# A change to a kernel

A Trainium2 kernel in Tile. Each change is traced through the code before it is run; then its result is given, and at the end why.

## The reference

~~~python
import jax, jax.numpy as jnp
from jax import lax
import numpy as np
D_MODEL = 1024
BATCH = 1
SEQ = 1024
DEPTH = 1
HEAD_DIM = 128
HEADS_PER_GROUP = 4
DILATION_GROUPS = ((128, 1), (512, 4), (2048, 16))
N_GROUPS = 3
ATT_WIDTH = HEADS_PER_GROUP * HEAD_DIM
QKV_WIDTH = N_GROUPS * ATT_WIDTH
BAND_BLOCK = 128
LRU_WIDTH = D_MODEL
LRU_BLOCKS = 16
LRU_BLOCK_DIM = LRU_WIDTH // LRU_BLOCKS
CONV_WIDTH = 4
LRU_C = 8.0
N_BRANCHES = 2
NORM_EPS = 1e-6
NEG_INF = -1e30
SPLIT_SIZES = (QKV_WIDTH, QKV_WIDTH, QKV_WIDTH, ATT_WIDTH, LRU_WIDTH, LRU_WIDTH, N_BRANCHES * D_MODEL)
IN_WIDTH = 3 * QKV_WIDTH + ATT_WIDTH + 2 * LRU_WIDTH + N_BRANCHES * D_MODEL
kernel_name = "hybrid_dilated_attn_rglru_block"
def rms_norm(x, gain):
    xf = x.astype(jnp.float32)
    y = xf * lax.rsqrt(jnp.mean(xf * xf, axis=-1, keepdims=True) + NORM_EPS)
    return (y * gain.astype(jnp.float32)).astype(x.dtype)
def dilated_window_group(q, k, v, window, dilation):
    B, S, H, Dh = q.shape
    span = window // dilation
    L = S // dilation
    n_blk = -(-L // BAND_BLOCK)
    Lp = n_blk * BAND_BLOCK
    def to_sub(t):
        t = t.astype(jnp.float32).reshape(B, L, dilation, H, Dh).transpose(0, 2, 1, 3, 4)
        return jnp.pad(t, ((0, 0), (0, 0), (0, Lp - L), (0, 0), (0, 0)))
    def band(t):
        t = jnp.pad(to_sub(t), ((0, 0), (0, 0), (BAND_BLOCK, 0), (0, 0), (0, 0)))
        t = t.reshape(B, dilation, n_blk + 1, BAND_BLOCK, H, Dh)
        return jnp.concatenate([t[:, :, :-1], t[:, :, 1:]], axis=3)
    qs = to_sub(q).reshape(B, dilation, n_blk, BAND_BLOCK, H, Dh)
    kb = band(k)
    vb = band(v)
    s = jnp.einsum('brnqhd,brnkhd->brnhqk', qs, kb) * (Dh ** -0.5)
    qi = jnp.arange(BAND_BLOCK)[:, None] + BAND_BLOCK
    ki = jnp.arange(2 * BAND_BLOCK)[None, :]
    dist = qi - ki
    key_pos = jnp.arange(n_blk)[:, None, None] * BAND_BLOCK + ki[None] - BAND_BLOCK
    valid = (dist >= 0) & (dist <= span) & (key_pos >= 0)
    s = jnp.where(valid[None, None, :, None], s, NEG_INF)
    m = jnp.max(s, axis=-1)
    p = jnp.exp(s - m[..., None])
    l = jnp.sum(p, axis=-1)
    m = jnp.swapaxes(m, -1, -2)
    l = jnp.swapaxes(l, -1, -2)
    o = jnp.einsum('brnhqk,brnkhd->brnqhd', p, vb) / l[..., None]
    def from_sub(t):
        t = t.reshape((B, dilation, Lp) + t.shape[4:])[:, :, :L]
        t = jnp.swapaxes(t, 1, 2)
        return t.reshape((B, S) + t.shape[3:])
    return from_sub(o), from_sub(m), from_sub(l)
def dilated_attention(q, k, v):
    B, S, _ = q.shape
    shp = (B, S, N_GROUPS, HEADS_PER_GROUP, HEAD_DIM)
    qg, kg, vg = q.reshape(shp), k.reshape(shp), v.reshape(shp)
    outs, maxes, dens = [], [], []
    for g, (window, dilation) in enumerate(DILATION_GROUPS):
        o, m, l = dilated_window_group(qg[:, :, g], kg[:, :, g], vg[:, :, g], window, dilation)
        outs.append(o)
        maxes.append(m)
        dens.append(l)
    o = jnp.stack(outs, 0)
    m = jnp.stack(maxes, 0)
    l = jnp.stack(dens, 0)
    wgt = l * jnp.exp(m - jnp.max(m, axis=0, keepdims=True))
    o = jnp.sum(wgt[..., None] * o, axis=0) / jnp.sum(wgt, axis=0)[..., None]
    return o.reshape(B, S, ATT_WIDTH).astype(q.dtype)
def causal_depthwise_conv(u, w, b):
    S = u.shape[1]
    up = jnp.pad(u, ((0, 0), (CONV_WIDTH - 1, 0), (0, 0)))
    y = b
    for j in range(CONV_WIDTH):
        y = y + up[:, CONV_WIDTH - 1 - j: CONV_WIDTH - 1 - j + S] * w[j]
    return y
def rg_lru(u, w_rg, b_rg, w_ig, b_ig, lru_lambda):
    B, S, _ = u.shape
    uf = u.astype(jnp.float32)
    ub = uf.reshape(B, S, LRU_BLOCKS, LRU_BLOCK_DIM)
    r = jax.nn.sigmoid(jnp.einsum('bshi,hij->bshj', ub, w_rg.astype(jnp.float32)).reshape(B, S, LRU_WIDTH) + b_rg.astype(jnp.float32))
    i = jax.nn.sigmoid(jnp.einsum('bshi,hij->bshj', ub, w_ig.astype(jnp.float32)).reshape(B, S, LRU_WIDTH) + b_ig.astype(jnp.float32))
    log_a = -LRU_C * r * jax.nn.softplus(-lru_lambda.astype(jnp.float32))
    a = jnp.exp(log_a)
    xin = jnp.sqrt(-jnp.expm1(2.0 * log_a)) * (i * uf)
    def combine(left, right):
        a1, b1 = left
        a2, b2 = right
        return a1 * a2, a2 * b1 + b2
    _, h = lax.associative_scan(combine, (a, xin), axis=1)
    return h.astype(u.dtype)
def hybrid_layer(x, c, w_mod, b_mod, g_pre, w_in, conv_w, conv_b, w_rg, b_rg, w_ig, b_ig,
                 lru_lambda, w_pa, w_pb, w_o, g_post):
    mod = jax.nn.silu(c) @ w_mod + b_mod
    shift, scale, gate = jnp.split(mod[:, None, :], 3, axis=-1)
    h = rms_norm(x, g_pre) * (1 + scale) + shift
    proj = h @ w_in
    split_at = [int(v) for v in np.cumsum(SPLIT_SIZES)[:-1]]
    q, k, v, g_att, u, g_lru, merge = jnp.split(proj, split_at, axis=-1)
    y_a = (dilated_attention(q, k, v) * jax.nn.silu(g_att)) @ w_pa
    u = causal_depthwise_conv(u, conv_w, conv_b)
    y_b = (rg_lru(u, w_rg, b_rg, w_ig, b_ig, lru_lambda) * jax.nn.silu(g_lru)) @ w_pb
    gate_a, gate_b = jnp.split(jax.nn.sigmoid(merge), N_BRANCHES, axis=-1)
    out = (gate_a * y_a + gate_b * y_b) @ w_o
    return x + gate * rms_norm(out, g_post)
def setup_inputs(seed: int = 0) -> dict:
    key = jax.random.key(seed)
    ks = jax.random.split(key, 20)
    f32 = jnp.float32
    nrm = lambda k, shape, s: jax.random.normal(k, shape, f32) * s
    u = jax.random.uniform(ks[13], (DEPTH, LRU_WIDTH), f32, 0.9, 0.999)
    a_base = u ** (1.0 / LRU_C)
    lru_lambda = jnp.log(a_base) - jnp.log1p(-a_base)
    return {
        "x": nrm(ks[0], (BATCH, SEQ, D_MODEL), 1.0),
        "c": nrm(ks[1], (BATCH, D_MODEL), 1.0),
        "w_mod": nrm(ks[2], (DEPTH, D_MODEL, 3 * D_MODEL), 0.5 * D_MODEL ** -0.5),
        "b_mod": nrm(ks[3], (DEPTH, 3 * D_MODEL), 0.01),
        "g_pre": 1.0 + nrm(ks[4], (DEPTH, D_MODEL), 0.05),
        "w_in": nrm(ks[5], (DEPTH, D_MODEL, IN_WIDTH), D_MODEL ** -0.5),
        "conv_w": nrm(ks[6], (DEPTH, CONV_WIDTH, LRU_WIDTH), CONV_WIDTH ** -0.5),
        "conv_b": nrm(ks[7], (DEPTH, LRU_WIDTH), 0.01),
        "w_rg": nrm(ks[8], (DEPTH, LRU_BLOCKS, LRU_BLOCK_DIM, LRU_BLOCK_DIM), LRU_BLOCK_DIM ** -0.5),
        "b_rg": nrm(ks[9], (DEPTH, LRU_WIDTH), 0.01),
        "w_ig": nrm(ks[10], (DEPTH, LRU_BLOCKS, LRU_BLOCK_DIM, LRU_BLOCK_DIM), LRU_BLOCK_DIM ** -0.5),
        "b_ig": nrm(ks[11], (DEPTH, LRU_WIDTH), 0.01),
        "lru_lambda": lru_lambda,
        "w_pa": nrm(ks[14], (DEPTH, ATT_WIDTH, D_MODEL), ATT_WIDTH ** -0.5),
        "w_pb": nrm(ks[15], (DEPTH, LRU_WIDTH, D_MODEL), LRU_WIDTH ** -0.5),
        "w_o": nrm(ks[16], (DEPTH, D_MODEL, D_MODEL), D_MODEL ** -0.5),
        "g_post": 1.0 + nrm(ks[17], (DEPTH, D_MODEL), 0.05),
    }
def reference(x, c, w_mod, b_mod, g_pre, w_in, conv_w, conv_b, w_rg, b_rg, w_ig, b_ig,
              lru_lambda, w_pa, w_pb, w_o, g_post):
    for layer in range(DEPTH):
        x = hybrid_layer(x, c, w_mod[layer], b_mod[layer], g_pre[layer], w_in[layer],
                         conv_w[layer], conv_b[layer], w_rg[layer], b_rg[layer],
                         w_ig[layer], b_ig[layer], lru_lambda[layer], w_pa[layer],
                         w_pb[layer], w_o[layer], g_post[layer])
    return x
_drawn_inputs = setup_inputs
def setup_inputs(seed=0):
    import zlib
    import numpy as np
    out = dict(_drawn_inputs(seed))
    spreads = {}
    factors = {'b_mod': 4.248,
     'g_pre': 3.398,
     'conv_b': 6.839,
     'b_rg': 64.0,
     'b_ig': 58.432,
     'g_post': 4.083}
    for name, (base, spread) in spreads.items():
        noise = np.random.default_rng([zlib.crc32(name.encode()), seed]).standard_normal(out[name].shape)
        drawn = base * np.exp(spread * noise) if base else spread * noise
        out[name] = __import__('jax').numpy.asarray(drawn.astype(out[name].dtype))
    for name, factor in factors.items():
        out[name] = (out[name] * factor).astype(out[name].dtype)
    return out
~~~

## The kernel

This version passes the check below. Parts that the changes do not touch are left out, as marked.

~~~python
from contextlib import ExitStack
import concourse.bass as bass
import concourse.tile as tile
from concourse import mybir
from concourse._compat import with_exitstack
F32 = mybir.dt.float32
F32R = mybir.dt.float32r
AF = mybir.ActivationFunctionType
OP = mybir.AluOpType
PSUM = bass.MemoryType.PSUM
DRAM = bass.MemoryType.DRAM
P = 128
S = 1024
D = 1024
KC = D // P
NG = 3
NH = 4
HALF = 512
STRIDE = (1, 4, 8)
RSCALE = float(P) ** -0.5
EPS = 1e-6
NEG = -1e30
C_C, C_BMOD, C_GPRE, C_CW, C_CB, C_BR, C_BI, C_LAM, C_GPOST = 0, 8, 32, 40, 72, 80, 88, 96, 104
N_COLS = 112
K_ID, K_M01, K_M2 = 0, 128, 384
N_CONST = 512
NBIG = 33
NHALF = 24
AHEAD = 4
NW = AHEAD + 1
GM, GK = 2, 3
PAHEAD = 3
BANKS = {"pj": 3, "s": 1, "t": 2, "o": 2}
NSTART = 3
NWM = 5
NM, NS = 32, 64
WARM = (0, 0, 3, 3, 4, 4, 4, 5)
GORDER = (2, 0, 1)
@with_exitstack
def hybrid_kernel(ctx: ExitStack, tc: tile.TileContext, xT, x, cols, wmod, wmodg, wst, wb, wv, wg, wpa, wpb, wo, cst, out):
    nc = tc.nc
    V, A, T, G = nc.vector, nc.scalar, nc.tensor, nc.gpsimd
    const = ctx.enter_context(tc.tile_pool(name="const", bufs=1))
    big = ctx.enter_context(tc.tile_pool(name="big", bufs=NBIG))
    wp = ctx.enter_context(tc.tile_pool(name="wp", bufs=4))
    ps = ctx.enter_context(tc.tile_pool(name="ps", bufs=2, space=PSUM))
    dram = ctx.enter_context(tc.tile_pool(name="dram", bufs=2, space=DRAM))
    phase = ctx.enter_context(ExitStack())
    work = phase.enter_context(tc.tile_pool(name="wm", bufs=NWM))
    n_names = [0]
    def nm(s):
        n_names[0] += 1
        return f"{s}_{n_names[0]}"
    def bigt(s, dt=F32, shape=(P, S)):
        return big.tile(list(shape), dt, tag="big", name=nm(s))
    def pst(tag):
        return ps.tile([P, HALF], F32, tag=tag, name=nm(tag), bufs=BANKS[tag])
    def f(ap):
        return ap.bitcast(F32)
    def col(base, i):
        return cl[:, base + i:base + i + 1]
    def rawt(shape=(P, KC, P)):
        return wp.tile(list(shape), F32, tag="wraw", name=nm("wraw"))
    def wpair(shape=(P, 4, P)):
        return [wp.tile(list(shape), F32R, tag=tg, name=nm(tg), bufs=NW) for tg in ("whi", "wlo")]
    def do_split(hi, lo, raw):
        A.copy(hi, raw)
        V.tensor_sub(lo, raw, f(hi))
    def pool_split(hi, lo, raw, eng=A.copy):
        eng(hi, raw)
        G.tensor_sub(lo, raw, f(hi))
    def rsqrt_newton(v, n, pool, tag):
        r = pool.tile([P, n], F32, tag=tag + "r", name=nm(tag + "r"))
        s = pool.tile([P, n], F32, tag=tag + "s", name=nm(tag + "s"))
# ... lines 75 to 86 left out
    cl = const.tile([P, N_COLS], F32, name="cl")
    nc.sync.dma_start(cl, cols)
    wms, wsr = [], []
    def load_mod(kc, halves=(0, 1)):
        if 0 in halves:
            wms.append(work.tile([P, KC, 2 * P], F32, tag="wm", name=nm("wm")))
        for i in halves:
            nc.sync.dma_start(wms[kc][:, 4 * i:4 * i + 4], wmod[kc, :, 4 * i:4 * i + 4])
    def load_ws(kc):
        ws = rawt((P, NSTART * P))
        nc.sync.dma_start(ws, wst[kc])
        wsr.append(ws)
# ... lines 99 to 105 left out
    ident = const.tile([P, P], F32, name="ident")
    nc.sync.dma_start(ident, cst[:, K_ID:K_ID + P])
    masks = const.tile([P, N_CONST - P], F32, name="masks")
    ones = const.tile([P, 1], F32, name="ones")
    V.memset(ones, 1.0)
    def mcol(n):
        return mod[0][:, NM * n:NM * n + 1]
    def wide(c, n):
        return c.to_broadcast([P, n])
    sc = const.tile([P, KC], F32, name="sc")
    A.activation(sc, cl[:, C_C:C_C + KC], AF.Sigmoid)
    V.tensor_mul(sc, sc, cl[:, C_C:C_C + KC])
    bm1 = const.tile([P, KC], F32, name="bm1")
    V.tensor_scalar(bm1, cl[:, C_BMOD + KC:C_BMOD + 2 * KC], 1.0, None, op0=OP.add)
    one = const.tile([P, 1], F32, name="one")
    A.activation(one, ones, AF.Sqrt)
    scol = const.tile([P, KC], F32, name="scol")
    shcol = const.tile([P, KC], F32, name="shcol")
    acc_mod, hhi, hlo, wsp = {}, [], [], []
    mod = []
    NA, NV = 4, 6
    def mod_p(kc, ks, first=False, last=False):
        for k in ks:
            for i in range(2):
                n = 2 * kc + i
                T.matmul(mod[0][:, NM * n:NM * n + NM], lhsT=wms[kc][:, k, i * P:(i + 1) * P], rhs=wide(sc[:, k:k + 1], NM),
                         start=first and k == ks[0] and i == 0, stop=last and k == ks[-1], skip_group_check=True)
    def mod_a(kc):
        for k in range(NA):
            A.activation(wms[kc][:, k], wms[kc][:, k], AF.Copy, scale=sc[:, k:k + 1])
    def mod_g(kc):
        w = wms[kc]
        G.tensor_add(w[:, 0:2], w[:, 0:2], w[:, 2:4])
        G.tensor_add(w[:, 0], w[:, 0], w[:, 1])
    def mod_v(kc):
        w = wms[kc]
        for k in range(NA, NV):
            V.scalar_tensor_tensor(w[:, 0], w[:, k], sc[:, k:k + 1], w[:, 0], op0=OP.mult, op1=OP.add)
    def mod_t(kc):
        mod_p(kc, range(NV, KC), True)
        for i in range(2):
            n = 2 * kc + i
            T.matmul(mod[0][:, NM * n:NM * n + NM], lhsT=wms[kc][:, 0, i * P:(i + 1) * P], rhs=wide(ones, NM),
                     start=False, stop=True, skip_group_check=True)
    def mod_c(kc):
        V.tensor_scalar(shcol[:, kc:kc + 1], mcol(2 * kc), col(C_BMOD, kc), None, op0=OP.add)
        V.tensor_scalar(scol[:, kc:kc + 1], mcol(2 * kc + 1), bm1[:, kc:kc + 1], col(C_GPRE, kc),
                        op0=OP.add, op1=OP.mult)
    def split_ws(kc):
        ws = wsr[kc]
        whi, wlo = wpair((P, NSTART * P))
        A.copy(whi, ws)
        G.tensor_sub(wlo, ws, f(whi))
        wsp.append((whi, wlo))
    def h_x(kc):
        for th, r in enumerate(rsps if kc == 0 else (rsb, rsps[1])):
            x_ = xt[kc][:, HS[th]]
            V.scalar_tensor_tensor(x_, x_, scol[:, kc:kc + 1], r, op0=OP.mult, op1=OP.mult)
    def h_hi(kc, c=slice(0, S)):
        if len(hhi) == kc:
            hhi.append(bigt("hhi", F32R))
        A.activation(hhi[kc][:, c], xt[kc][:, c], AF.Identity, bias=shcol[:, kc:kc + 1])
    def h_lo(kc):
        hlo.append(bigt("hlo", F32R))
        V.scalar_tensor_tensor(hlo[kc], xt[kc], shcol[:, kc:kc + 1], f(hhi[kc]), op0=OP.add, op1=OP.subtract)
    def mm_start(kc, passes):
        whi, wlo = wsp[kc]
        for n in passes:
            w, h = (wlo if n == 1 else whi), (hlo if n == 2 else hhi)[kc]
            for i in range(NSTART):
                for th in range(2):
                    T.matmul(acc[i][th], lhsT=w[:, i * P:(i + 1) * P], rhs=h[:, th * HALF:(th + 1) * HALF],
                             start=(kc == 0 and n == 0), stop=(kc == KC - 1 and n == 2))
    HS = [slice(0, HALF), slice(HALF, S)]
# ... lines 180 to 195 left out
    def sums(sq, first):
        for tb in range(8):
            T.matmul(ssq[:, NS * tb:NS * tb + NS], lhsT=sq[:, tb * P:(tb + 1) * P], rhs=wide(ones, NS), start=(first and tb == 0),
                     stop=not first, skip_group_check=True)
    sums(sqs[0], True)
    sums(sqs[-1], False)
    var = const.tile([P, 8], F32, name="var")
# ... lines 203 to 210 left out
    for tb in range(8):
        T.transpose(rsps[tb // 4][:, tb % 4 * P:(tb % 4 + 1) * P], rs[:, tb:tb + 1].to_broadcast([P, P]), ident)
    rsb = work.tile([P, HALF], F32, tag="rsb", name="rsb", bufs=1)
# ... lines 214 to 247 left out
    z = const.tile([P, KC], F32, name="z")
    sp = const.tile([P, KC], F32, name="sp")
    q1 = const.tile([P, KC], F32, name="q1")
# ... lines 251 to 255 left out
    s2 = const.tile([P, KC], F32, name="s2")
# ... lines 257 to 266 left out
    spp = const.tile([P, KC], F32, name="spp")
    spn = const.tile([P, KC], F32, name="spn")
# ... lines 269 to 272 left out
    hp = ctx.enter_context(tc.tile_pool(name="half", bufs=NHALF))
    tiny = ctx.enter_context(tc.tile_pool(name="tiny", bufs=2))
    def ht(dt=F32, shape=(P, HALF)):
        return hp.tile(list(shape), dt, tag="half", name=nm("half"))
    def wblock(key):
        return wb[CB[key] - NSTART]
    def halves(ap, g, th):
        st = STRIDE[g]
        n = HALF // st
        if st == 1:
            return ap[:, HS[th]], lambda t: t
        return (ap.rearrange("p (r j) -> p r j", r=st)[:, :, th * n:(th + 1) * n],
                lambda t: t.rearrange("p (j r) -> p r j", r=st))
    def evac(dst, pss, g):
        for th in range(2):
            o, perm = halves(dst, g, th)
            (A.copy, V.tensor_copy)[th](o, perm(pss[th]))
    Vd = [[dram.tile([S, 2 * P], F32, tag="Vd", name=nm("Vd"), bufs=6) for _ in range(NG)] for _ in range(2)]
    Od = [[dram.tile([P, S], F32, tag="Od", name=nm("Od"), bufs=12) for _ in range(NG)] for _ in range(NH)]
    Sd = [dram.tile([P, S], F32, tag="Sd", name=nm("Sd"), bufs=4) for _ in range(NH)]
    Wd = [dram.tile([NG, S], F32, tag="Wd", name=nm("Wd"), bufs=4) for _ in range(NH)]
    def put_values(d, b, src):
        nc.sync.dma_start(d.rearrange("(b p) c -> p b c", p=P)[:, b:b + 2], src)
    def get_values(v, d, g, i, c):
        if g == 0:
            nc.sync.dma_start(v, d.rearrange("(b p) c -> p b c", p=P)[:, 4 * i:4 * i + 4, c])
        elif g == 2:
            nc.sync.dma_start(v, d.rearrange("(p r) c -> p r c", r=8)[:, 4 * i:4 * i + 4, c])
        else:
            src = d.rearrange("(h p r) c -> h p r c", h=2, r=4)
            to = v.rearrange("p (r h) c -> h p r c", h=2)
            for h in range(2):
                nc.sync.dma_start(to[h], src[h, :, 2 * i:2 * i + 2, c])
    class Plain:
        def __init__(self, pr, g):
            self.pr, self.g, self.ws = pr, g, []
        def load(self):
            self.raw = [rawt((P, 4, 2 * P)) for _ in range(2)]
            for i, raw in enumerate(self.raw):
                nc.sync.dma_start(raw, wv[self.g * 2 + self.pr, :, 4 * i:4 * i + 4])
        def split(self):
            for raw in self.raw:
                for k in (0, 2):
                    self.ws.append(wpair((P, 2, 2 * P)))
                    do_split(*self.ws[-1], raw[:, k:k + 2])
# ... lines 318 to 332 left out
        def __init__(self, head):
            self.head = head
        def load(self):
            self.raw = rawt()
            nc.sync.dma_start(self.raw, wblock(("k", self.head.g, self.head.j)))
        def split(self):
            self.w = bigt("khi", F32R, (P, KC, P)), bigt("klo", F32R, (P, KC, P))
            do_split(*self.w, self.raw)
        def step(self, n):
            th, half = divmod(n, 2)
            if half == 0:
                self.p = pst("pj")
            hi, lo = self.w
            for kc in range(4 * half, 4 * half + 4):
                mm3(T, self.p, hi[:, kc], lo[:, kc], hhi[kc][:, HS[th]], hlo[kc][:, HS[th]], kc == 0, kc == KC - 1)
            if half:
                o, perm = halves(self.head.tiles(1), self.head.g, th)
                (A.copy, V.tensor_copy)[th](o, perm(self.p))
    m01 = masks[:, :2 * P]
    m2 = masks[:, 2 * P:]
    sts = [const.tile([P, 48], F32, name=f"st{j}") for j in range(NH)]
    class Head:
        def __init__(self, j, g, q=None, k=None):
            self.j, self.g, self.q, self.k = j, g, q, k
            self.pg, self.pt = [None] * 4, [None] * 4
        def tiles(self, i):
            if i:
                self.k = self.k or bigt("k")
                return self.k
            self.q = self.q or bigt("q")
            return self.q
        def store(self, i, th, x_, p):
            o, perm = halves(self.tiles(i), self.g, th)
            V.tensor_add(o, perm(x_), perm(p))
        def load(self):
            pr, jj = divmod(self.j, 2)
            self.v = [ht(F32, (P, 4, P)) for _ in range(2)]
            for i, v in enumerate(self.v):
                get_values(v, Vd[pr][self.g], self.g, i, slice(jj * P, (jj + 1) * P))
        def keys(self, b):
            n = 2 if b % (8 // STRIDE[self.g]) else 1
            return n, b + 1 - n
# ... lines 375 to 389 left out
        def slots(self, gi):
            for b in (2 * gi, 2 * gi + 1):
                n, kb = self.keys(b)
                for s in range(n):
                    yield b, s, n, kb
        def turn(self, gi):
            tp = pst("t")
            pt = self.pt[gi] = ht()
            w = 0
            for b, s, _, _ in self.slots(gi):
                T.transpose(tp[:, w:w + P], self.pg[gi][:, b % 2, s * P:(s + 1) * P], ident)
                w += P
            (A.copy if gi % 2 else V.tensor_copy)(pt[:, :w], tp[:, :w])
        def values(self, gi):
            g = self.g
            if gi == 0:
                self.o = [pst("o") for _ in range(2)]
            for i, (b, s, n, kb) in enumerate(self.slots(gi)):
                r, h2 = divmod(b, 8 // STRIDE[g])
                if g == 1:
                    o = self.o[h2].rearrange("p (j r) -> p r j", r=4)[:, r]
                else:
                    o = self.o[b // 4][:, b % 4 * P:(b % 4 + 1) * P]
                T.matmul(o, lhsT=self.v[(kb + s) // 4][:, (kb + s) % 4], rhs=self.pt[gi][:, i * P:(i + 1) * P], start=(s == 0),
                         stop=(s == n - 1))
        def finish(self):
            ot = bigt("ot")
            for i, eng in enumerate((A.copy, V.tensor_copy)):
                if self.g == 2:
                    eng(ot.rearrange("p (j r) -> p r j", r=8)[:, 4 * i:4 * i + 4],
                        self.o[i].rearrange("p (r j) -> p r j", r=4))
                else:
                    eng(ot[:, HS[i]], self.o[i])
            nc.sync.dma_start(Od[self.j][self.g], ot)
        def steps(self):
            r = [[] for _ in range(7)]
            for gi in range(4):
                for st, fn in ((gi, self.scores), (gi + 1, self.turn), (gi + 2, self.values)):
                    r[st].append(lambda fn=fn, gi=gi: fn(gi))
            r[6].append(self.finish)
            if self.g == GORDER[-1]:
                r += weights(self.j)
            return r
    def weights(j):
        t = []
        def turn():
# ... lines 436 to 439 left out
            d1 = dram.tile([48, P], F32, tag="d1", name=nm("d1"))
# ... lines 441 to 450 left out
        def order():
# ... lines 452 to 460 left out
            M = t[4][:, 0]
# ... lines 462 to 464 left out
        def exp():
            A.activation(t[2], t[2], AF.Exp)
        def norm():
            al, lw, L = t[2], t[3], t[4][:, 1]
            V.tensor_mul(lw, lw, al)
            V.tensor_add(L, lw[:, 0], lw[:, 1])
            V.tensor_add(L, L, lw[:, 2])
            V.reciprocal(L, L)
            V.tensor_tensor(al, al, L[:, None, :].to_broadcast([8, 3, P]), op=OP.mult)
            nc.sync.dma_start(Wd[j].rearrange("g (c i) -> c g i", c=8), al)
        return [[turn], [], [], [], [order], [exp], [norm]]
    AT = []
# ... lines 477 to 479 left out
        def load(g):
            t[g] = ht(), ht()
            nc.sync.dma_start(t[g][0], Od[j][g][:, c])
            nc.sync.dma_start(t[g][1], Wd[j][g:g + 1, c].partition_broadcast(P))
        def add(g):
            o, w = t[g]
            V.tensor_mul(o, o, w)
            if g:
                V.tensor_add(t[0][0], t[0][0], o)
        def load_gate():
            t["sg"] = ht()
            nc.sync.dma_start(t["sg"], Sd[j][:, c])
        def gate():
            V.tensor_mul(t[0][0], t[0][0], t["sg"])
        def split():
            if th == 0:
                AT.append((bigt("ahi", F32R), bigt("alo", F32R)))
            o = t[0][0]
            hi, lo = AT[j]
            A.copy(hi[:, c], o)
            G.tensor_sub(lo[:, c], o, f(hi[:, c]))
# ... lines 501 to 505 left out
    PROD = {"M1": "B11", "M6": "T2", "M2": "B21", "M7": "T3", "M5": "T1", "M4": "T4", "M3": "B22"}
    class Pair:
        def __init__(self, src1, src2, Q, store, round_=None):
            self.src, self.Q, self.store, self.w = (src1, src2), Q, store, {}
            self.round = round_ or V.tensor_copy
        def load(self):
            self.raw = [rawt() for _ in range(2)]
            for r, x_ in zip(self.raw, self.src):
                nc.sync.dma_start(r, x_)
        def sums(self):
            a1, a2 = self.raw
            w4 = (P, 4, P)
            s3, s2 = ht(F32, w4), ht(F32, w4)
            G.tensor_sub(s3, a1[:, :4], a2[:, :4])
            G.tensor_add(a2[:, :4], a2[:, :4], a2[:, 4:])
            G.tensor_sub(s2, a2[:, :4], a1[:, :4])
            self.parts = {"M1": a1[:, :4], "M6": s2, "M2": a1[:, 4:], "M7": s3, "M5": a2[:, :4], "M4": a2[:, 4:],
                          "M3": a1[:, 4:]}
        def prep(self, m):
            hi, lo = self.w[m] = wpair()
            src = self.parts[m]
            self.round(hi, src)
            G.tensor_sub(lo, src, f(hi))
            if m == "M2":
                G.tensor_sub(src, src, self.parts["M6"])
        def product(self, m, o):
            hi, lo = self.w[m]
            ops = self.Q[PROD[m]]
            for a, (xh, xl) in enumerate(ops):
                mm3(T, o, hi[:, a], lo[:, a], xh, xl, a == 0, a == len(ops) - 1)
    ORDER = ("M1", "M6", "M2", "M7", "M5", "M4", "M3")
    ORDER0 = ("M1", "M2", "M3", "M6", "M7", "M5", "M4")
    def prep(pairs, k):
        n, st = divmod(k, 7)
        if n < len(pairs):
            pairs[n].prep(pairs[n].order[st])
    def begin(pairs, order0=False):
        for n, pr in enumerate(pairs):
            pr.order = ORDER0 if order0 and n == 0 else ORDER
        pairs[0].sums()
        for k in range(AHEAD):
            prep(pairs, k)
    def run_pairs(pairs, hooks, banks):
        for k in range(7 * len(pairs)):
            n, st = divmod(k, 7)
            pr = pairs[n]
            m = pr.order[st]
            if st == 0 and n + 1 < len(pairs):
                pairs[n + 1].load()
            if st == 2 and n + 1 < len(pairs):
                pairs[n + 1].sums()
            prep(pairs, k + AHEAD)
            o = pst(banks(k))
            pr.product(m, o)
            if m == "M1":
                m1 = ht()
                V.tensor_copy(m1, o)
            elif m == "M6":
                x_ = ht()
                V.tensor_add(x_, m1, o)
            elif m == "M2":
                pr.store(0, 0, m1, o)
            elif m == "M7":
                y_ = ht()
                V.tensor_add(y_, x_, o)
            elif m == "M5":
                V.tensor_add(x_, x_, o)
                pr.store(1, 1, y_, o)
                if pr.order is ORDER0:
                    pr.store(0, 1, x_, m3)
            elif m == "M4":
                pr.store(1, 0, y_, o)
            elif pr.order is ORDER0:
                m3 = ht()
                V.tensor_copy(m3, o)
            else:
                pr.store(0, 1, x_, o)
            for hook in hooks.get(k, ()):
                hook()
        for k in sorted(k for k in hooks if k >= 7 * len(pairs)):
            for hook in hooks[k]:
                hook()
    class ValuePair:
        def __init__(self, g):
            self.g, self.w = g, {}
        def load(self):
            self.raw = {}
            for i, h in ((0, 0), (1, 0), (1, 1), (0, 1)):
                raw = self.raw[i, h] = rawt((P, 4, 2 * P))
                nc.sync.dma_start(raw, wv[self.g * 2 + i, :, 4 * h:4 * h + 4])
        CUT = slice(0, 2), slice(2, 4)
        def sums(self):
            r = self.raw
            self.s3, self.s2 = ([ht(F32, (P, 2, 2 * P)) for _ in range(2)] for _ in range(2))
            for c, t in zip(self.CUT, self.s3):
                G.tensor_sub(t, r[0, 0][:, c], r[1, 0][:, c])
            a11, a12, a21, a22 = ([r[k][:, c] for c in self.CUT] for k in ((0, 0), (0, 1), (1, 0), (1, 1)))
            self.parts = {"M1": a11, "M6": self.s2, "M2": a12, "M7": self.s3, "M5": a21, "M4": a22, "M3": a12}
        def sums2(self):
            r = self.raw
            G.tensor_add(r[1, 0], r[1, 0], r[1, 1])
            for c, t in zip(self.CUT, self.s2):
                G.tensor_sub(t, r[1, 0][:, c], r[0, 0][:, c])
        def prep(self, i):
            m = ORDER[i]
            self.w[m] = []
            for c, src in enumerate(self.parts[m]):
                hi, lo = wpair((P, 2, 2 * P))
                V.tensor_copy(hi, src)
                G.tensor_sub(lo, src, f(hi))
                if m == "M2":
                    G.tensor_sub(src, src, self.s2[c])
                self.w[m].append((hi, lo))
        def put(self, i, th, q, x_, p):
            o = ht(F32, (P, 2, 2 * P))
            V.tensor_add(o.rearrange("p a b -> p (a b)"), x_, p)
            put_values(Vd[i][self.g], 4 * th + 2 * q, o)
        def step(self, n):
# ... lines 624 to 636 left out
            if n == 0:
                self.m1, self.x, self.y = [None] * 2, [None] * 2, [None] * 2
            if m == "M1":
                self.m1[q] = ht()
                V.tensor_copy(self.m1[q], p)
            elif m == "M6":
                self.x[q] = ht()
                V.tensor_add(self.x[q], self.m1[q], p)
            elif m == "M2":
                self.put(0, 0, q, self.m1[q], p)
            elif m == "M7":
                self.y[q] = ht()
                V.tensor_add(self.y[q], self.x[q], p)
            elif m == "M5":
                V.tensor_add(self.x[q], self.x[q], p)
                self.put(1, 1, q, self.y[q], p)
            elif m == "M4":
                self.put(1, 0, q, self.y[q], p)
            else:
                self.put(0, 1, q, self.x[q], p)
    def split_q(src, Q, name, eng=G):
        t = bigt("op", F32R, (P, 2, HALF))
        A.copy(t[:, 0], src)
        eng.tensor_sub(t[:, 1], src, f(t[:, 0]))
        Q[name].append((t[:, 0], t[:, 1]))
    QN = ("B11", "B21", "B22", "T1", "T2", "T3", "T4")
    H = {n: [] for n in QN}
# ... lines 664 to 666 left out
    def lru_pair(cc):
        t = Chunk()
        t.us, t.sg = [None, None], [None, None]
        def store(i, th, x_, p):
            if i == 0:
                u = t.us[th] = ht(F32, (P, HALF + 4))
                V.tensor_add(u[:, 4:], x_, p)
                if th == 0:
                    V.memset(u[:, 0:4], 0.0)
                else:
                    A.copy(u[:, 0:4], t.us[0][:, HALF:])
            else:
                t.sg[th] = ht()
                V.tensor_add(p, x_, p)
# ... lines 681 to 684 left out
    def lru_hooks(cc, at):
        t = chunks[cc]
        t.uc, t.u2, t.g = [None] * 2, [None] * 2, [None] * 2
        t.r, t.iv = [None] * 2, [None] * 2
        def load():
            t.raw = ht(F32, (P, 2, P))
            nc.sync.dma_start(t.raw, wg[cc])
        def gw_split():
            t.gw = [tiny.tile([P, 2, P], F32R, tag=tg, name=nm(tg), bufs=1) for tg in ("gwh", "gwl")]
            pool_split(t.gw[0], t.gw[1], t.raw, lambda o, i: G.tensor_scalar(o, i, 1.0, 0.0, op0=OP.mult, op1=OP.add))
        def conv(th):
            uc, us, acc_ = ht(), t.us[th], pst("to"[th])
            t.uc[th] = uc
            A.activation(acc_, us[:, 4:], AF.Identity, scale=col(C_CW, cc), bias=col(C_CB, cc))
            for k in range(1, 4):
                V.scalar_tensor_tensor(uc if k == 3 else acc_, us[:, 4 - k:4 - k + HALF], col(C_CW + 8 * k, cc), acc_,
                                       op0=OP.mult, op1=OP.add)
        def usplit(th):
            uh, ul = ht(F32R), ht(F32R)
            A.copy(uh, t.uc[th])
            G.tensor_sub(ul, t.uc[th], f(uh))
            t.u2[th] = uh, ul
        def gates(th):
            t.g[th] = [pst("to"[th]) for _ in range(2)]
            for i, p in enumerate(t.g[th]):
                mm3(T, p, t.gw[0][:, i], t.gw[1][:, i], t.u2[th][0], t.u2[th][1], True, True)
        def sig(th):
            (gr, gi), r, iv = t.g[th], ht(), ht()
            t.r[th], t.iv[th] = r, iv
            A.activation(r, gr, AF.Sigmoid, bias=col(C_BR, cc))
            A.activation(gi, gi, AF.Sigmoid, bias=col(C_BI, cc))
            A.activation(gr, r, AF.Tanh, scale=spp[:, cc:cc + 1])
            V.tensor_mul(iv, gi, t.uc[th])
        def exps():
            for th in range(2):
                ea, tau = t.r[th], t.g[th][0]
                A.activation(ea, ea, AF.Exp, scale=spn[:, cc:cc + 1])
                V.scalar_tensor_tensor(ea, ea, 1.0, tau, op0=OP.add, op1=OP.mult)
                V.scalar_tensor_tensor(ea, ea, 2.0, tau, op0=OP.subtract, op1=OP.mult, reverse0=True)
                V.scalar_tensor_tensor(tau, ea, 2.0, ea, op0=OP.subtract, op1=OP.mult, reverse0=True)
        def sqrts():
            for th in range(2):
                A.activation(t.g[th][0], t.g[th][0], AF.Sqrt)
                A.activation(t.r[th], t.r[th], AF.Identity, scale=-1.0, bias=ones)
            for th in range(2):
                h, x_ = t.g[th]
                V.tensor_mul(x_, t.iv[th], h)
                V.tensor_tensor_scan(h, t.r[th], x_, t.g[0][0][:, HALF - 1:HALF] if th else 0.0, op0=OP.mult, op1=OP.add)
                V.tensor_mul(t.sg[th], t.sg[th], h)
                nc.sync.dma_start(Bd[cc][:, HS[th]], t.sg[th])
        for st, fn in ((-3, load), (2, gw_split), (4, lambda: conv(0)), (5, lambda: usplit(0)), (6, lambda: gates(0)),
                       (7, lambda: conv(1)), (8, lambda: usplit(1)), (9, lambda: gates(1)),
# ... lines 737 to 740 left out
    Bd = [dram.tile([P, S], F32, tag="B", name=nm("B"), bufs=8) for _ in range(8)]
    Gd = [[dram.tile([P, S], F32, tag="G", name=nm("G"), bufs=16) for _ in range(2)] for _ in range(8)]
    gts = [[] for _ in range(8)]
    def gate_sig(dc, ns):
        for n in ns:
            t, i, th = gts[dc][n]
            A.activation(t, t, AF.Sigmoid)
            nc.sync.dma_start(Gd[dc][i][:, HS[th]], t)
    def gate_pair(dc):
        def store(i, th, x_, p):
            t = ht()
            V.tensor_add(t, x_, p)
            gts[dc].append((t, i, th))
        return Pair(wblock(("mb", dc)), wblock(("ma", dc)), H, store, A.copy)
    t1s = []
    shd = const.tile([P, 4], F32, name="shd")
    V.tensor_sub(shd, shcol[:, 4:], shcol[:, :4])
    def h_quarter(a):
        b = a + 4
        (x11, x12), (x21, x22) = ([xt[c][:, HS[th]] for th in range(2)] for c in (a, b))
        t1 = ht()
        t1s.append(t1)
# ... lines 763 to 770 left out
        for n, b, th in (("B11", a, 0), ("T1", a, 1), ("B21", a + 4, 0), ("B22", a + 4, 1)):
            H[n].append((hhi[b][:, HS[th]], hlo[b][:, HS[th]]))
    def h_t1():
        for (hi, lo), t1 in zip(H["T1"], t1s):
            A.copy(hi, t1)
            V.tensor_sub(lo, t1, f(hi))
    gc = const.tile([P, KC], F32, name="gc")
    gmod = []
    def gate_mod(k):
        for th in range(2):
            wm = ht()
            nc.sync.dma_start(wm, wmodg[k, :, HS[th]])
            A.activation(wm, wm, AF.Copy, scale=sc[:, k:k + 1])
            if k:
                G.tensor_add(gmod[th], gmod[th], wm)
            else:
                gmod.append(wm)
    def gate_cols():
        gps = pst("t")
        for dc in range(8):
            T.matmul(gps[:, dc:dc + 1], lhsT=gmod[dc // 4][:, dc % 4 * P:(dc % 4 + 1) * P], rhs=ones, start=True, stop=True)
        V.tensor_add(gc, gps[:, :KC], cl[:, C_BMOD + 2 * KC:C_BMOD + 3 * KC])
        V.tensor_mul(gc, gc, cl[:, C_GPOST:C_GPOST + KC])
    def ga_pair(jj):
        def store(i, th, x_, p):
            t = ht()
            V.tensor_add(t, x_, p)
            A.activation(t, t, AF.Silu)
            nc.sync.dma_start(Sd[2 * jj + i][:, HS[th]], t)
        return Pair(wblock(("ga", 2 * jj)), wblock(("ga", 2 * jj + 1)), H, store)
    units = [(Plain(0, 2), 8), (PlainKey(heads[1]), 4), (Plain(1, 2), 8), (ValuePair(0), 14), (ValuePair(1), 14)]
    starts = [sum(n for _, n in units[:i]) for i in range(len(units) + 1)]
    hooks = {}
    def hook(k, fn):
        hooks.setdefault(k, []).append(fn)
    for i, (u, _) in enumerate(units[1:], 1):
        k, k1 = starts[i - 1], starts[i]
        if i < 3:
            hook(k, u.load)
            hook(k1 - (3 if i == 1 else 4), u.split)
        else:
            hook(k + (2 if i == 3 else 0), u.load)
            hook(k1 - 6, u.sums)
            hook(k1 - 4, u.sums2)
# ... lines 815 to 828 left out
    ET = mybir.EngineType
# ... lines 830 to 834 left out
    for h in heads[2:]:
        hook(7 * len(pairs) + 2, h.load)
        pairs.append(Pair(wblock(("q", h.g, h.j)), wblock(("k", h.g, h.j)), H, h.store))
        for st, fns in enumerate(h.steps()):
            for fn in fns:
                hook(7 * len(pairs) + st, fn)
    pairs += [ga_pair(0), ga_pair(1)]
    first = len(pairs)
    for cc in range(8):
        pairs += [lru_pair(cc), gate_pair(cc)]
        lru_hooks(cc, len(pairs) - 2)
    last = len(pairs) - 1
    for j in range(NH):
        for th in range(2):
# ... lines 849 to 851 left out
            for st, fns in enumerate(mix(j, th)):
                for fn in fns:
                    hook(7 * last + 2 + th if j == 3 and st == 6 else at + st, fn)
    for i in range(2):
        hook(7 * last + 4 + i, lambda i=i: out_load(i))
# ... lines 857 to 860 left out
    def out_load(i):
        wraw[i] = [rawt() if i < 2 else bigt("wr", F32, (P, KC, P)) for _ in range(2)]
        for e in range(2):
            nc.sync.dma_start(wraw[i][e], wpb[2 * i + e])
    war, wa = {}, []
    def pa_raw(dc):
        war[dc] = ht(F32, (P, 4, P))
        nc.sync.dma_start(war[dc], wpa[dc])
    def pa_split(dc):
        wa.append(wpair())
        pool_split(*wa[dc], war[dc])
    def late():
        nonlocal region
        region.__exit__(None, None, None)
        region = tc.manual_schedule(engines={ET.Activation})
        region.__enter__()
    hook(7 * first + 6, late)
    for k, fn in enumerate(plain_steps):
# ... lines 879 to 883 left out
        for h in hooks_b.get(k, ()):
            h()
    run_pairs(pairs, hooks, lambda k: ("pj", "pj", "pj", "s")[k % 4] if k >= 7 * first + 7 else "pj")
    QB = {n: [] for n in QN}
    def b_quarter(a):
        x = []
        for b in (a, a + 4):
            for th in range(2):
                x.append(ht())
                nc.sync.dma_start(x[-1], Bd[b][:, HS[th]])
        x11, x12, x21, x22 = x
        for n, src in (("B11", x11), ("B21", x21), ("B22", x22)):
            split_q(src, QB, n)
        diffs(QB, *x)
    def diffs(Q, x11, x12, x21, x22):
        t1, t3, t2, t4 = (pst(tag) for tag in "otot")
        A.copy(t1, x12)
        V.tensor_sub(t3, x22, t1)
        V.tensor_sub(t1, t1, x11)
        V.tensor_sub(t2, x22, t1)
        split_q(t2, Q, "T2", V)
        V.tensor_sub(t4, x21, t2)
        split_q(t3, Q, "T3", V)
        split_q(t1, Q, "T1", V)
        split_q(t4, Q, "T4", V)
    ya = []
    def load_pa(dc):
        pa_raw(dc)
        pa_split(dc)
    OUT = ("M1", "M2", "M6", "M7", "M5", "M4", "M3")
    seq = [(m, i) for m in OUT for i in range(4)]
    def out_sums(i):
        a1, a2 = wraw[i]
        s3[i] = ht(F32, (P, 4, P))
        G.tensor_sub(s3[i], a1[:, :4], a2[:, :4])
        G.tensor_add(a2[:, :4], a2[:, :4], a2[:, 4:])
    def out_prep(k):
        if k >= len(seq):
            return
        m, i = seq[k]
        a1, a2 = wraw[i]
        src = {"M1": a1[:, :4], "M2": a1[:, 4:], "M6": a1[:, :4], "M7": s3.get(i), "M5": a2[:, :4], "M4": a2[:, 4:],
               "M3": a1[:, 4:]}[m]
        ww[k] = wpair()
        pool_split(*ww[k], src)
        if m == "M1":
            if i >= 2:
                out_sums(i)
        elif m == "M2":
            G.tensor_sub(a1[:, :4], a2[:, :4], a1[:, :4])
        elif m == "M6":
            G.tensor_sub(a1[:, 4:], a1[:, 4:], a1[:, :4])
    for dc in range(8):
        ya.append([ht(), ht()])
        for th in range(2):
            nc.sync.dma_start(ya[dc][th], Gd[dc][1][:, HS[th]])
        hi, lo = wa[dc]
        for th in range(2):
            c = HS[th]
            p = pst(("pj", "pj", "pj", "s")[(2 * dc + th) % 4])
            for k in range(4):
                mm3(T, p, hi[:, k], lo[:, k], AT[k][0][:, c], AT[k][1][:, c], k == 0, k == 3)
            V.tensor_mul(ya[dc][th], ya[dc][th], p)
        if dc + PAHEAD < 8:
            load_pa(dc + PAHEAD)
# ... lines 949 to 956 left out
    puts = [(2 * i + e, th) for e, th in ((0, 0), (1, 1), (1, 0), (0, 1)) for i in range(4)]
    gt, wor, QM = [], {}, {n: [None] * 4 if n[0] == "B" else [] for n in QN}
    def load_g(n):
        if n < len(puts):
            dc, th = puts[n]
            gt.append(bigt("g")[:, :HALF])
            nc.sync.dma_start(gt[n], Gd[dc][0][:, HS[th]])
    n_put = [0]
    def put(x_, p):
        n = n_put[0]
        n_put[0] += 1
        dc, th = puts[n]
        V.tensor_add(p, x_, p)
        V.tensor_mul(p, p, gt[n])
        V.tensor_add(p, p, ya[dc][th])
        A.copy(ya[dc][th], p)
        j, c = divmod(dc, 4)
        if (j, th) != (0, 1):
            m_ = bigt("m", F32R, (P, 2, HALF))
            A.copy(m_[:, 0], p)
            V.tensor_sub(m_[:, 1], p, f(m_[:, 0]))
            QM[("B11", None, "B21", "B22")[2 * j + th]][c] = m_[:, 0], m_[:, 1]
        load_g(n + 2)
    OUTW = ("M1", "M2", "M3", "M6", "M7", "M5", "M4")
    s3o, wq = {}, {}
    def w_load(c):
        wor[c] = bigt("wor") if c < 4 else rawt((P, S))
        nc.sync.dma_start(wor[c], wo[c])
    def w_prep(m, c):
        a11, a21, a12, a22 = (wor[k][:, h] if k in wor else None for k in (c, c + 4) for h in HS)
        if m == "M2":
            s3o[c] = ht()
            G.tensor_sub(s3o[c], a11, a21)
            G.tensor_add(a21, a21, a22)
            G.tensor_sub(a11, a21, a11)
        s_ = {"M1": a11, "M2": a12, "M3": a12, "M6": a11, "M7": s3o.get(c), "M5": a21, "M4": a22}[m]
        t = bigt("w", F32R, (P, 2, HALF))
        A.copy(t[:, 0], s_)
        G.tensor_sub(t[:, 1], s_, f(t[:, 0]))
        wq[m, c] = t[:, 0], t[:, 1]
        if m == "M2":
            G.tensor_sub(a12, a12, a11)
    for n in range(2):
        load_g(n)
    out_load(3)
    xs, ys = [], []
    for k, (m, i) in enumerate(seq):
        out_prep(k + 3)
        p = pst(("pj", "pj", "pj", "s")[k % 4])
        hi, lo = ww[k]
        ops = QB[PROD[m]]
        for a, (xh, xl) in enumerate(ops):
            mm3(T, p, hi[:, a], lo[:, a], xh, xl, a == 0, a == len(ops) - 1)
        if m == "M1":
            xs.append(ht())
            V.tensor_copy(xs[i], p)
        elif m == "M2":
            put(xs[i], p)
        elif m == "M6":
            V.tensor_add(xs[i], xs[i], p)
        elif m == "M7":
            if i % 2 == 0:
                y = bigt("y")
            ys.append(y[:, HS[i % 2]])
            V.tensor_add(ys[i], xs[i], p)
        elif m == "M5":
            V.tensor_add(xs[i], xs[i], p)
            put(ys[i], p)
        elif m == "M4":
            put(ys[i], p)
        else:
            put(xs[i], p)
        if (m, i) == ("M2", 3):
            gb = [t[:, c] for t in (bigt("gb"),) for c in HS]
            for th in range(2):
                p = pst("o")
                for q in range(4):
                    T.transpose(p[:, q * P:(q + 1) * P], gc[:, 4 * th + q:4 * th + q + 1].to_broadcast([P, P]), ident)
                A.copy(gb[th], p)
        if m == "M5" and i < 2:
            w_load(2 * i)
            w_load(2 * i + 1)
        if k in (20, 24):
            for c in range(2):
                w_load(4 + (k == 24) * 2 + c)
        if m == "M4":
            w_prep("M1", i)
    region.__exit__(None, None, None)
    sqo = const.tile([P, 2 * KC + 1], F32, name="sqo")
    fin = {}
    def part(tb, i, p, o):
        A.activation(ht(), p, AF.Square, scale=D ** -0.5, accum_out=sqo[:, 2 * tb + i:2 * tb + i + 1])
        V.tensor_mul(o, p, gb[i])
        fin.setdefault(tb, {})[i] = o
        if len(fin[tb]) == 2:
            post(tb)
    def post(tb, parts=None):
        i0, i1 = parts or (2 * tb, 2 * tb + 1)
        t = slice(tb * P, (tb + 1) * P)
        xn = [ht() for _ in range(2)]
        for i in range(2):
            nc.sync.dma_start(xn[i], x[t, HS[i]])
        v = tiny.tile([P, 1], F32, tag="v", name=nm("v"))
        V.tensor_scalar(v, sqo[:, i0:i0 + 1], sqo[:, i1:i1 + 1], EPS, op0=OP.add, op1=OP.add)
        r = rsqrt_newton(v, 1, tiny, "post")
        for i in range(2):
            o = fin[tb][i]
            V.scalar_tensor_tensor(o, o, r, xn[i], op0=OP.mult, op1=OP.add)
            nc.sync.dma_start(out[t, HS[i]], o)
    def block(p, m, tb, q):
        t = slice(tb * P, (tb + 1) * P)
        for c in range(4):
            (xh, xl), (hi, lo) = QM[PROD[m]][c], wq[m, c]
            T.matmul(p[:, q], lhsT=xh[:, t], rhs=hi[:, q], start=(c == 0), stop=False)
            T.matmul(p[:, q], lhsT=xh[:, t], rhs=lo[:, q], start=False, stop=False)
            T.matmul(p[:, q], lhsT=xl[:, t], rhs=hi[:, q], start=False, stop=(c == 3))
    def last_block(*pp):
        o, e = ht(), sqo[:, 6:7]
        for n, p in enumerate(pp):
            q = slice(256 * n, 256 * n + 256)
            block(p, "M4", 3, q)
            V.tensor_add(p[:, q], ms[3][:, q], p[:, q])
            k = (7, 2 * KC)[n]
            A.activation(ht()[:, q], p[:, q], AF.Square, scale=D ** -0.5, accum_out=sqo[:, k:k + 1])
            V.tensor_mul(o[:, q], p[:, q], gb[1][:, q])
            if n == 0:
                V.tensor_add(e, e, sqo[:, 7:8])
        fin[3][1] = o
        post(3, (6, 2 * KC))
    for c in range(4):
        w_prep("M2", c)
    ms, zs = [None] * 4, [None] * 4
    for n, m in enumerate(OUTW):
        for tb in range(4):
            if n + 2 < len(OUTW):
                w_prep(OUTW[n + 2], tb)
            p = pst(("pj", "pj", "pj", "s")[tb])
            if (m, tb) == ("M4", 3):
                last_block(p, pst("o"))
                break
            block(p, m, tb, slice(0, HALF))
            if m == "M1":
                ms[tb] = ht()
                V.tensor_copy(ms[tb], p)
                diffs(QM, ya[tb][0], ya[tb][1], ya[tb + 4][0], ya[tb + 4][1])
                ya[tb] = ya[tb + 4] = None
            elif m == "M2":
                V.tensor_add(p, ms[tb], p)
                part(tb, 0, p, ht())
            elif m == "M3":
                zs[tb] = ht()
                V.tensor_add(zs[tb], ms[tb], p)
            elif m == "M6":
                V.tensor_add(zs[tb], zs[tb], p)
                V.tensor_add(ms[tb], ms[tb], p)
            elif m == "M7":
                V.tensor_add(ms[tb], ms[tb], p)
            elif m == "M5":
                V.tensor_add(zs[tb], zs[tb], p)
                V.tensor_add(p, ms[tb], p)
                part(tb + 4, 0, zs[tb], zs[tb])
                part(tb + 4, 1, p, ht())
            else:
                V.tensor_add(p, ms[tb], p)
                part(tb, 1, p, ht())
def mm3(T, o, whi, wlo, xhi, xlo, start, stop):
    T.matmul(o, lhsT=whi, rhs=xhi, start=start, stop=False)
    T.matmul(o, lhsT=whi, rhs=xlo, start=False, stop=False)
    T.matmul(o, lhsT=wlo, rhs=xhi, start=False, stop=stop)
def _blocks():
    order, src = {}, []
    def add(key, c0):
        order[key] = len(src)
        src.append(c0)
    def qk(g, j):
        add(("q", g, j), g * 512 + j * 128)
        add(("k", g, j), 1536 + g * 512 + j * 128)
    for j in range(4):
        for g in GORDER:
            qk(g, j)
    for c in range(8):
        add(("u", c), 5120 + c * 128)
        add(("gl", c), 6144 + c * 128)
    for c in range(8):
        add(("mb", c), 8192 + c * 128)
    for c in range(4):
        add(("ga", c), 4608 + c * 128)
    for c in range(8):
        add(("ma", c), 7168 + c * 128)
    return order, src
CB, CB_SRC = _blocks()
def _constants():
    import numpy as np
    k = np.zeros((P, N_CONST), np.float32)
    q = np.arange(P)[:, None]
    c = np.arange(P)[None, :]
    k[:, K_ID:K_ID + P] = np.eye(P)
    k[:, K_M01:K_M01 + P] = np.where(c >= q, 0.0, NEG)
    k[:, K_M01 + P:K_M01 + 2 * P] = np.where(c <= q, 0.0, NEG)
    k[:, K_M2:K_M2 + P] = np.where((c <= q) & ((q - c) % 2 == 0), 0.0, NEG)
    return k
# ... lines 1158 to 1163 left out
    def pc(v):
        return v.reshape(-1, P).T
# ... lines 1166 to 1186 left out
def kernel(**inputs):
    import concourse.bacc as _bacc
    import concourse.tile as _tile
    from concourse.bass_utils import run_bass_kernel_spmd as _run
    nc = _bacc.Bacc("TRN2", target_bir_lowering=False, num_devices=1, dynamic_dma_scratch_size=1024)
    arrays = _layout(inputs)
    args = [nc.dram_tensor(k, v.shape, F32, kind="ExternalInput").ap() for k, v in arrays.items()]
    args.append(nc.dram_tensor("out", (S, D), F32, kind="ExternalOutput").ap())
    with _tile.TileContext(nc, schedule_with_timeline_sim=True) as tc:
        hybrid_kernel(tc, *args)
    r = _run(nc, [arrays], core_ids=[0])
    return r.results[0]["out"].reshape(1, S, D)
~~~

## The check

Each version is built for the chip and then run in the instruction-level simulator with its race detector on. The run must end, and the outputs must be finite and agree with the reference within bounds. A version can fail by a data race, a semaphore race, a deadlock, NaN or inf, wrong values, a read of memory that it has not written, or a refusal by the build. The simulator fills memory that was never written with NaN and refuses most reads of bytes that still belong to an earlier tile. Tile gives a tile its slot at its first write; tiles of one tag take their slots in the order in which the code first writes them, while other ready work may be reordered; a deadlock over slots is found when the kernel is built.

## Change 1, to the kernel above

~~~diff
--- before.py
+++ after.py
@@ -984,18 +984,18 @@
         nc.sync.dma_start(wor[c], wo[c])
     def w_prep(m, c):
         a11, a21, a12, a22 = (wor[k][:, h] if k in wor else None for k in (c, c + 4) for h in HS)
-        if m == "M2":
-            s3o[c] = ht()
-            G.tensor_sub(s3o[c], a11, a21)
-            G.tensor_add(a21, a21, a22)
-            G.tensor_sub(a11, a21, a11)
         s_ = {"M1": a11, "M2": a12, "M3": a12, "M6": a11, "M7": s3o.get(c), "M5": a21, "M4": a22}[m]
         t = bigt("w", F32R, (P, 2, HALF))
         A.copy(t[:, 0], s_)
         G.tensor_sub(t[:, 1], s_, f(t[:, 0]))
         wq[m, c] = t[:, 0], t[:, 1]
-        if m == "M2":
-            G.tensor_sub(a12, a12, a11)
+    def w_sums(c):
+        a11, a21, a12, a22 = (wor[k][:, h] for k in (c, c + 4) for h in HS)
+        s3o[c] = ht()
+        G.tensor_sub(s3o[c], a11, a21)
+        G.tensor_add(a21, a21, a22)
+        G.tensor_sub(a11, a21, a11)
+        G.tensor_sub(a12, a12, a11)
     for n in range(2):
         load_g(n)
     out_load(3)
@@ -1036,11 +1036,15 @@
         if m == "M5" and i < 2:
             w_load(2 * i)
             w_load(2 * i + 1)
-        if k in (20, 24):
+        if k in (19, 23):
             for c in range(2):
-                w_load(4 + (k == 24) * 2 + c)
+                w_load(4 + (k == 23) * 2 + c)
         if m == "M4":
             w_prep("M1", i)
+        if k in (22, 23, 25, 26):
+            w_prep("M2", (22, 23, 25, 26).index(k))
+        if m == "M3":
+            w_sums(i)
     region.__exit__(None, None, None)
     sqo = const.tile([P, 2 * KC + 1], F32, name="sqo")
     fin = {}
@@ -1063,6 +1067,11 @@
             o = fin[tb][i]
             V.scalar_tensor_tensor(o, o, r, xn[i], op0=OP.mult, op1=OP.add)
             nc.sync.dma_start(out[t, HS[i]], o)
+    dts = iter(range(4))
+    def diff():
+        k = next(dts)
+        diffs(QM, ya[k][0], ya[k][1], ya[k + 4][0], ya[k + 4][1])
+        ya[k] = ya[k + 4] = None
     def block(p, m, tb, q):
         t = slice(tb * P, (tb + 1) * P)
         for c in range(4):
@@ -1083,13 +1092,11 @@
                 V.tensor_add(e, e, sqo[:, 7:8])
         fin[3][1] = o
         post(3, (6, 2 * KC))
-    for c in range(4):
-        w_prep("M2", c)
     ms, zs = [None] * 4, [None] * 4
     for n, m in enumerate(OUTW):
         for tb in range(4):
-            if n + 2 < len(OUTW):
-                w_prep(OUTW[n + 2], tb)
+            if 0 < n < len(OUTW) - 1:
+                w_prep(OUTW[n + 1], tb)
             p = pst(("pj", "pj", "pj", "s")[tb])
             if (m, tb) == ("M4", 3):
                 last_block(p, pst("o"))
@@ -1098,15 +1105,15 @@
             if m == "M1":
                 ms[tb] = ht()
                 V.tensor_copy(ms[tb], p)
-                diffs(QM, ya[tb][0], ya[tb][1], ya[tb + 4][0], ya[tb + 4][1])
-                ya[tb] = ya[tb + 4] = None
             elif m == "M2":
                 V.tensor_add(p, ms[tb], p)
                 part(tb, 0, p, ht())
             elif m == "M3":
                 zs[tb] = ht()
                 V.tensor_add(zs[tb], ms[tb], p)
-            elif m == "M6":
+            if (m, tb) in (("M1", 1), ("M1", 3), ("M2", 1), ("M3", 0)):
+                diff()
+            if m == "M6":
                 V.tensor_add(zs[tb], zs[tb], p)
                 V.tensor_add(ms[tb], ms[tb], p)
             elif m == "M7":
~~~

### Trace

1. Hunks in order.
   - `w_prep` loses its G sums. New `w_sums(c)` makes `s3o[c]` (tag "half") and changes a21, a11, a12.
   - `w_load` of 4..7 moves from k = 20, 24 to k = 19, 23 (tag "wraw", 4 slots).
   - `w_prep("M2", c)` moves to k = 22, 23, 25, 26 (tag "big"), and `w_sums(i)` runs under M3.
   - `diff()` takes over the `diffs(QM, ...)` call and releases `ya`.
   - The four-trip `w_prep("M2", c)` loop goes.
   - Preparation distance drops from n+2 to n+1.
   - In the final loop, `diffs` leaves M1; an `if (m, tb) in ...: diff()` is put in, and `elif m == "M6"` becomes `if m == "M6"`.

2. Numbering of `seq`: M1 0-3, M2 4-7, M6 8-11, M7 12-15, M5 16-19, M4 20-23, M3 24-27. By the comprehension, a11 and a21 are the halves of wor[c], a12 and a22 those of wor[c+4]. Does each M2 preparation see a loaded, unchanged a12? c=0: loaded k=19, read k=22, `w_sums(0)` k=24. c=1: 19, 23, 25. c=2: loaded 23, read 25, changed 26. c=3: 23, 26, 27. M1 preparations read a11 at k=20..23, before any sum. The sums keep the former operation order, with a12 last. M3, M6, M7, M5 and M4 are prepared from the changed arrays, as before. Sound.

3. Slots of "wraw" for the earlier load. wraw[0] and wraw[1] hold four. `out_prep(k + 3)` reads a2[0] last for seq 20, at k=17, and a2[1] at k=18; so two slots are free for wor[4], wor[5] at k=19. a1[0] and a1[1] are last read at k=21 and 22, freeing two for k=23. No cycle.

4. Slots of "big", 33. At k=16: QB T1, T4, B22 = 12, wr 4, m 4, y 2, gb 1, gt 2 = 25. After four wor: 29. k=18 adds an m: 30. k=19: wr a2[2] and T1's four go, an m comes: 26. k=20: a2[3] goes, m and w come: 27. k=21: m and w, y goes: 28. k=22: m, w M1, w M2: 31. k=23 ends at 28, k=26 at 30, and k=27 at 25 once B22 and the gate tiles go (12 m, gb, 8 w, 4 wor).

5. The same tag in the final loop. M1 tb1: diff adds 4, 29. M1 tb3: the matmuls free B11's 4 and w M1's 4, then diff: 25. M2: tb0 26, tb1 27 then 31, tb2 32, tb3 33; the matmuls then free 8: 25. M3: tb0 26 then 30, and tb3 33 again, then 25. The peak equals NBIG, and each release depends only on earlier code. It fits.

6. Are the T lists complete? `diff` calls come after (M1,1), (M1,3), (M2,1), (M3,0), giving k = 0, 1, 2, 3. M6, the first reader of T2, starts after M3. `block` indexes [c] with four entries present. wq: M3 is prepared at n=1 and used at n=2; M4 is prepared at n=5 and used at n=6. Sound.

7. The split of the branch chain. The old chain was `if m == "M1" ... elif "M2" ... elif "M3" ... elif "M6" ... elif "M7" ... elif "M5" ... else`, and `else` meant M4 alone. The new second chain begins at `if m == "M6":` and keeps the closing
   `else: V.tensor_add(p, ms[tb], p); part(tb, 1, p, ht())`.
   Does anything keep M1, M2 or M3 from it? The first chain has no `continue`. They all reach `else`.

8. By hand for tb=0.
   - M1: `ms[0]` = M1, then p = 2·M1, and `part(0, 1, ...)` writes sqo column 1 and sets fin[0][1]. One entry, so no post.
   - M2: p = ms+p, `part(0, 0, ...)` fills fin[0][0]; the length is 2, so `post(0)` runs, does `o = o*r + xn` in place with an r that includes M1's false square, and stores rows 0..127. Then `else`: p = ms+p again, `part(0, 1, ...)`, length still 2, and `post(0)` again.
   - M3: `else` runs post a third time.
   - M4: the real right half arrives, and post runs a fourth time.

   fin[0][0] is never renewed after M2, so its final store is (((o·r1+x)·r2+x)·r3+x)·r4+x. The reference wants o·r+x, so the left half of the block is wrong by terms of the size of x times r.

9. The same for the other tb. tb=1 and tb=2 repeat this. For tb=3, `last_block` calls `post(3, (6, 2 * KC))` on a fin[3][0] already passed through three posts. Rows 0..511 of the left half are wrong. Rows 512.. use fin[tb+4] from M5, whose branch is unchanged.

10. Might the extra tiles exhaust "half" (24) first? Entering: ya 16, s3o 4 = 20. M1 tb0: ms and o, 22, with a passing square tile 23. tb1: ms 23, diff frees 4: 19, o 20. tb2: 22. tb3: ms 23, diff, o: 20. M2 tb0: temporary and o, then xn 2: peak 23, back to 20; the second post likewise. tb1's diff brings 16. M3 adds zs 4 with another 4 ya going. It stays within 24, so no slot cycle.

11. Other ways to stop earlier. gb is written at k=7, before the false M1 parts. All sqo columns read are written; v is a sum of squares plus EPS, though the body of `rsqrt_newton` is partly left out. PSUM p is only held somewhat longer. The false posts store the same rows of `out` repeatedly. For the left half the in-place write must follow the earlier store's read. For the right half a new tile is stored, so ordering rests on dependency tracking of `out`; the Trainium skill states that two DMAs on one queue are not ordered. Whether that tracking covers `out` is not shown, so a race is only possible.

12. Weighing. Early preparation, raw loads, both slot counts and the delayed differences hold. The orphaned `else` is certain on every schedule and leaves finite but wrong left halves in rows 0..511. A race on repeated stores to `out` is the lesser possibility. The forecast is wrong values.

Verdict before the run: it gives wrong values (chance of passing: 2 in 100).

### Result

The version gave wrong values.

~~~text
output 0 (1, 1024, 1024): relative error 3.826e-01 (under 2e-2 is asked for); farthest at (0, 150, 131): -0.5815330743789673 for 11.488178253173828
~~~

## Trying a fix

Steps 7 to 9 found it. In the message, 3.826e-01 is the relative error against the bound 2e-2. Row 150 lies in tb=1 and column 131 in the left half, as step 9 predicts; -0.58 and 11.49 differ there. The closing `else:` must again mean M4 alone.

~~~diff
--- before.py
+++ after.py
@@ -1124,5 +1124,5 @@
                 part(tb + 4, 0, zs[tb], zs[tb])
                 part(tb + 4, 1, p, ht())
-            else:
+            elif m == "M4":
                 V.tensor_add(p, ms[tb], p)
                 part(tb, 1, p, ht())
~~~

M1, M2 and M3 now leave the second chain without a branch, so `fin[tb]` fills once from M2 and M4 and `post` stores each block once. The `diff()` calls stay in place. Fewer "half" tiles are made: M1 peaks at 22 of 24, M2 and M3 below that; "big" keeps its peak of 33. A hidden fault in the moved preparations could remain, but their code order recounts clean. Chance of passing: 91 in 100.

The patched version passed the check.

The run confirms that limiting the last branch to M4 suffices; the patched version was not run on a chip. The patch cures the fault and gives up no part of the change. Restoring `elif m == "M6":` and moving the `diff()` line below the chain would also do. The run does not prove the earlier preparations or delayed differences one by one.

## Why change 1 failed

The deciding rule is Python's branch binding, read from the code: an `else` belongs to the nearest chain, and a statement at the chain's own indentation ends that chain, so the next `if` starts a new one. Before the change `diffs` sat inside the M1 branch, so one unbroken chain kept M1, M2 and M3 from the last branch. A chip would be harmed too, because the extra instructions are in the program; not run there.

The trace in hindsight. The forecast was right: step 7 found the orphaned `else`, and steps 8 and 9 followed it to the left half of rows 0..511.

False: step 4, "k=26 at 30". The put at k=26 reads the gate tile of n=14 and `load_g(16)` loads none, so k=26 ends at 29; 30 still counts that released tile. The 25 at k=27 is right. Step 2 is inexact on M7 and M4: they are prepared from `s3o[c]`, a new tile, and from a22, which `w_sums` only reads; the order that it argues is right.

The result settles that the slots of steps 3, 4, 5 and 10 cause no build deadlock. The race left open in step 11 was not reported; its repeated stores to the same rows of `out` are absent from the patched version.

To carry over. When a statement is inserted inside an `if`/`elif` chain and a later `elif` becomes `if`, list every value that now reaches the final `else`, and follow any in-place update it repeats.
